# A change to a kernel

A Trainium2 kernel in raw Bass. Each change is traced through the code before it is run; then its result is given, and at the end why.

## The inputs

From the reference program:

~~~python
D_MODEL = 1024
BATCH = 1
SEQ = 256
DEPTH = 1
D_MIX = D_MODEL
POOL_WIDTH = D_MIX // 4
POOL_WINDOWS = (2, 4, 8, 16)
N_POOL_GROUPS = len(POOL_WINDOWS)
POOL_GROUP_DIM = POOL_WIDTH // N_POOL_GROUPS
SSD_WIDTH = D_MIX - POOL_WIDTH
SSD_HEAD_DIM = 64
SSD_HEADS = SSD_WIDTH // SSD_HEAD_DIM
SSD_GROUPS = 4
SSD_HEADS_PER_GROUP = SSD_HEADS // SSD_GROUPS
SSD_STATE = 128
SSD_CONV = 4
SSD_CHUNK = 128
SSD_CONV_DIM = SSD_WIDTH + 2 * SSD_GROUPS * SSD_STATE
IN_PROJ_DIM = POOL_WIDTH + SSD_WIDTH + SSD_CONV_DIM + SSD_HEADS
N_EXPERT_GROUPS = 4
EXPERTS_PER_GROUP = 8
N_EXPERTS = N_EXPERT_GROUPS * EXPERTS_PER_GROUP
TOP_K = 2
EXPERT_FF = 512
MOE_BLOCK = 128
NORM_EPS = 1e-6
MEM_LEN = 256
MLA_NOPE = 128
MLA_ROPE = 64
MLA_V = 128
MLA_HEADS = D_MODEL // MLA_V
MLA_KV_RANK = 256
GLA_HEADS = 4
GLA_DK = D_MODEL // 2 // GLA_HEADS
GLA_DV = D_MODEL // GLA_HEADS
GLA_GATE_RANK = 16
GLA_GATE_NORMALIZER = 16.0
GLA_CHUNK = 64
MEM_HEADS = 4
MEM_DQK = 64
N_BRANCHES = 3
def setup_inputs(seed=0):
    out = dict(first_inputs(seed))
    for name, value in second_inputs(seed + 1).items():
        if name != "x":
            out[name + "_2"] = value
    return out
def setup_inputs(seed=0):
    import zlib
    import numpy as np
    out = dict(_drawn_inputs(seed))
    spreads = {}
    factors = {'conv_b': 2.973,
     'b_group': 8.0,
     'b_router': 3.723,
     'g_mix_2': 3.92,
     'b_gate_2': 27.073,
     'g_ckv_2': 32.594,
     'g_q_nope_2': 35.291,
     'g_k_nope_2': 38.649,
     'g_q_rope_2': 53.38,
     'g_k_rope_2': 47.509,
     'b_gla_gate_2': 25.459,
     'g_gla_out_2': 72.471,
     'g_mem_2': 28.91,
     'g_q_mem_2': 28.091,
     'g_k_mem_2': 22.442,
     'g_ffn_2': 12.485}
    for name, (base, spread) in spreads.items():
        noise = np.random.default_rng([zlib.crc32(name.encode()), seed]).standard_normal(out[name].shape)
        drawn = base * np.exp(spread * noise) if base else spread * noise
        out[name] = __import__('jax').numpy.asarray(drawn.astype(out[name].dtype))
    for name, factor in factors.items():
        out[name] = (out[name] * factor).astype(out[name].dtype)
    return out
~~~

## The kernel

This version passes the check below. Parts that the changes do not touch are left out, as marked.

~~~python
from contextlib import ExitStack
import numpy as np
import concourse.bass as bass
from concourse import mybir
ALU = mybir.AluOpType
ACT = mybir.ActivationFunctionType
AX = mybir.AxisListType
F32 = mybir.dt.float32
F32R = mybir.dt.float32r
I32 = mybir.dt.int32
U32 = mybir.dt.uint32
P = 128
D = 1024
T = 256
TT = T // P
# ... lines 16 to 25 left out
MAXB = NE + 2 * T // SLOTS
MH, NOPE, ROPE, VD, KVR = 8, 128, 64, 128, 256
GH, DK, DV, GRANK = 4, 128, 256, 16
EH, EQ, EV = 4, 64, 256
# ... lines 30 to 47 left out
for _n, _c in (("ident", P), ("tri", P), ("strict", P), ("ones", P), ("seg_mask", P), ("causal", 3 * P),
# ... lines 49 to 53 left out
def constants():
# ... lines 55 to 59 left out
    put("ident", p == f)
# ... lines 61 to 134 left out
class WeightRing:
    def __init__(self, ps, slots, landed):
        self.ps, self.slots, self.landed = ps, slots, landed
        self.n, self.loads, self.taken, self.free_at = len(slots), 0, 0, {}
    def take(self, pe):
# ... lines 140 to 142 left out
        return self.slots[k % self.n]
    def last_use(self, bank_name, k=None):
        self.free_at[self.taken - 1 if k is None else k] = bank_name
    def wait_used(self, eng, k):
        at = self.free_at[k]
        if isinstance(at, tuple):
            eng.wait_ge(*at)
        else:
            self.ps.wait_filled(eng, at)
    def load(self, sp, view, src, need=None):
        k = self.loads
        self.loads += 1
        if k >= self.n:
            self.wait_used(sp, k - self.n)
        if need:
            sp.wait_ge(*need)
        s = k % self.n
        sp.dma_start(view(self.slots[s]), src).then_inc(self.landed[s], 16)
def build(nc, a, out):
    ctx = ExitStack()
    with ctx:
# ... lines 164 to 181 left out
        C = {n: cst[:, x:x + w] for n, (x, w) in CONST_COLS.items()}
        ident, ones = C["ident"], C["ones"]
# ... lines 184 to 191 left out
        kmT = v3(sb("mem_keysT", 2 * T)[:, :], 2)
# ... lines 193 to 201 left out
        work, work_r = twin("work", 14840)
# ... lines 203 to 212 left out
        banks = [ctx.enter_context(nc.psum_tensor(f"bank{i}", [P, 512], F32)) for i in range(8)]
        def flat(v):
            return v.rearrange("p a b -> p (a b)")
# ... lines 216 to 234 left out
        diff = kmT
        r_mem = area(raw_f)
        xtok = v3(r_mem(TT * 1280), TT)
        prevT = v3(r_mem(GROUPS * RPG * HD), GROUPS)
        xdt = v3(hT_sb[:, 0:TT * SSD_W], TT)
        seg2 = [v3(cv_f[:, n * RPG * P:(n + 1) * RPG * P], RPG) for n in range(2)]
        s_mem = area(ring_mem[:, 4 * 4096:5 * 4096])
        segs = [v3(s_mem(RPG * P), RPG) for _ in range(TT * GROUPS)]
        mrow = [s_mem(512) for _ in range(2)]
        t_mem = area(ring_mem[:, 5 * 4096:6 * 4096])
        mem_x = v3(t_mem(TT * D), TT)
        memT = v3(t_mem(KD * T), KD)
        zt = [mem_x[:, t, 0:SSD_W] for t in range(TT)]
        xcd = ce_f[:, 0:SSD_W]
        ybuf = ce_f[:, SSD_W:SSD_W + RPG * HD]
        m3 = area(work[:, TT * D:])
        xeT = v3(m3(KD * P), KD)
        hs = m3(D)
        ge, gt, sT = (m3(4 * P) for _ in range(3))
        osb = m3(D)
        mk, msq = flat(kmT), osb[:, 0:TT * EH * EQ]
        pick = v3(m3(TT * P), TT)
        wr = v3(m3(KD * (EG + NE)), KD)
        acc_f = m3(TT * D)
        acc = v3(acc_f, TT)
        diag = v3(acc_f[:, D:2 * D], 8)
        slot_rows, gate_rows = m3(2 * T), m3(2 * T)
        share_f = m3(2 * T)
        slot_id = m3(P)
        m2 = area(work[:, :], extra)
        ysum, obr = v3(m2(TT * D), TT), v3(m2(TT * D), TT)
        pr_f, pT_f = m2(3 * TT * T), m2(2 * TT * T)
        pr, pT = ([f_[:, n * TT * T:(n + 1) * TT * T] for n in range(m)] for f_, m in ((pr_f, 3), (pT_f, 2)))
        QW = MH * (NOPE + ROPE)
        q = [vm_sb[:, 0:QW], m2(QW)]
        ckv = [v3(c_, 1) for c_ in (vm_sb[:, QW:QW + KVR + ROPE], flat(kmT)[:, 0:KVR + ROPE])]
        used2 = 2 * TT * D + 5 * TT * T + QW
        def branch_area():
            return area(work[:, used2:], extra)
# ... lines 274 to 286 left out
        b0 = area(flat(gv))
        qm = v3(b0(TT * EH * EQ), TT)
        qmT = v3(b0(2 * T), 2)
        qsq = v3(b0(TT * EH * EQ), TT)
# ... lines 291 to 296 left out
        qsqs = [flat(qnT)[:, 0:QW], flat(knT)[:, 0:QW]]
# ... lines 298 to 307 left out
        S = {}
        def ev(name):
            if name not in S:
                S[name] = sem(name)
            return S[name]
# ... lines 313 to 316 left out
        slots = [ring_mem[:, i * 4096:(i + 1) * 4096] for i in range(6)]
        ring = WeightRing(ps, slots[:4], [ev(f"weights_landed_{i}") for i in range(4)])
        low_slots = [ring_mem_r[:, i * 4096:(i + 1) * 4096] for i in range(4)]
        high_slots = [ring_mem_r[:, i * 4096:(i + 1) * 4096] for i in (4, 5)]
        ring2 = WeightRing(ps2, slots[:4], [ev(f"late_weights_landed_{i}") for i in range(4)])
        xw_landed = [ev(f"expert_weights_landed_{i}") for i in range(6)]
# ... lines 323 to 369 left out
        BESIDE = [[("ada", 4), ("mk", 0), ("mk", 1), ("adaT", 4)], [("mv", 0, 0), ("mv", 0, 1), ("ada", 5), ("adaT", 5)],
# ... lines 371 to 377 left out
        FFN_LOAD = len(LATE_A) + 1 + len(LATE_B) + 2
# ... lines 379 to 383 left out
        def _(pe):
            mm = nc.tensor.matmul
            def transposes(ps, name, reader, pieces):
                bank = ps.fill(pe, name, reader)
                for src, col in pieces:
                    n, w = src.shape[0], src.shape[1]
                    last = nc.tensor.transpose(bank[0:w, col:col + n], src, ident[0:n, 0:n])
                ps.full(name, last)
            def all_channels(ps, name, src):
                for j in range(4):
                    transposes(ps, f"{name}{j}", ("dve", "act")[j % 2],
                               [(src[:, t, (2 * j + b) * P:(2 * j + b + 1) * P], b * T + t * P)
# ... lines 396 to 443 left out
            for s_ in range(2, 6):
                wd = IN_SLOTS[s_][1]
                w = cols_of(wd)(ring.take(pe))
                channels_out(ps, f"xb{2 * (s_ - 2)}", "act", hT, w, 0)
                if s_ < 5:
                    channels_out(ps, f"xb{2 * (s_ - 2) + 1}", "act", hT, w, 256)
                    ring.last_use(f"xb{2 * (s_ - 2) + 1}")
# ... lines 451 to 500 left out
            def beside(step):
                for what, n, *t in BESIDE[step]:
# ... lines 503 to 506 left out
                    else:
                        t, part, width, col = (n, 0, 256, 0) if what == "mk" else (
                            t[0], n, (256, 512, 256)[n], 256 if n == 0 else 0)
                        if t == 0 and (what == "mk" or n):
                            mem_w[part] = (cols_of(MEM_SLOTS[part][1])(ring.take(pe)), ring.taken - 1)
                        w, k = mem_w[part]
                        name = f"mk{t}" if what == "mk" else f"mv{n}{t}"
                        bank = ps.fill(pe, name, "dve" if what == "mk" else "act")
# ... lines 515 to 578 left out
            last = mm(bank[0:1, 0:P], be, ident, start=True, stop=True)
            ps.full("experts", last)
            pe.wait_ge(ev("routed"), 1)
            pairs = pe.value_load(meta[0:1, P:P + 1], min_val=4, max_val=MAXB // 2)
            last_pair = pe.value_load(meta[0:1, P + 1:P + 2], min_val=3, max_val=MAXB // 2 - 1)
            gA, gB, hA, hB, tA, tB, oA, oB = banks
            def gather(i):
                pe.wait_ge(ev("slots_picked"), i + 1)
                for k in range(KD):
                    dst = (gA, gB)[k // 4][:, (k % 4) * P:(k % 4) * P + P]
                    for t in range(TT):
                        last = mm(dst, xn[:, t, k * P:k * P + P], pick[:, t, :], start=(t == 0), stop=(t == TT - 1))
                    if k % 4 == 3:
                        last.then_inc(ev("gather_filled"), 1)
            def hidden(i):
# ... lines 594 to 597 left out
                for part in range(2):
                    for b in range(2):
                        pe.wait_ge(xw_landed[3 * b + part], i * 16 + 16)
                    w = [slots[3 * b + part].rearrange("p (k n) -> p k n", k=4) for b in range(2)]
                    for k in range(4):
                        for n, dst in enumerate((hA, hB)):
                            for b in range(2):
                                last = mm(dst[SLOTS * b:SLOTS * b + SLOTS, :],
                                          xeT[:, 4 * part + k, b * SLOTS:b * SLOTS + SLOTS],
                                          w[b][:, k, n * 512:n * 512 + 512], start=(part == 0 and k == 0),
                                          stop=(part == 1 and k == 3))
                            if part and k == 3:
                                last.then_inc(ev("hidden_filled"), 1)
                    if part == 0:
                        last.then_inc(ev("first_halves_used"), 1)
            def hidden_transposes(i):
                pe.wait_ge(ev("hidden_out_by_act"), i + 1)
                pe.wait_ge(ev("hidden_out_by_dve"), i + 1)
                pe.wait_ge(ev("hidden_gated"), i)
                for f in range(8):
                    last = nc.tensor.transpose((tA, tB)[f // 4][:, (f % 4) * P:(f % 4) * P + P], hs[:, f * P:f * P + P],
# ... lines 619 to 630 stand in the diff
                            last = mm(dst[SLOTS * b:SLOTS * b + SLOTS, :], sT[:, f * P + b * SLOTS:f * P + b * SLOTS + SLOTS],
                                      w[b][:, f, n_ * 512:n_ * 512 + 512], start=(f == 0), stop=(f == 3))
                    last.then_inc(ev(("rows_filled_for_act", "rows_filled_for_dve")[n_]), 1)
            def combine(m, t):
                if t == 0:
                    pe.wait_ge(ev("rows_out_by_act"), m + 1)
                    pe.wait_ge(ev("rows_out_by_dve"), m + 1)
                    pe.wait_ge(ev("shares_ready"), m + 1)
                else:
                    pe.wait_ge(ev("parts_added"), m * 4 + 3)
                for n_, dst in enumerate((oA, oB)):
                    mm(dst[:, :], share_f[:, t * P:t * P + P], osb[:, n_ * 512:n_ * 512 + 512], start=True,
                       stop=True).then_inc(ev("parts_filled"), 1)
            for r in ("dve", "act"):
                pe.wait_ge(ps.drained[r], ps.count[r])
# ... lines 646 to 665 stand in the diff
                hidden_transposes(i)
# ... lines 667 to 673 stand in the diff
                bank = ps2.fill(pe, f"s_{name}", "dve")
                for t in range(TT):
                    at, w = ((0, P), (P, T))[t] if causal else (t * T, T)
                    n = len(qs)
                    for m, (qa, ka) in enumerate(zip(qs, ks)):
                        last = mm(bank[:, at:at + w], qa[:, t * P:t * P + P], ka[:, 0:w], start=(m == 0), stop=(m == n - 1))
                ps2.full(f"s_{name}", last)
            def pieces(causal):
                return ((0, 0), (1, 0), (1, 1)) if causal else ((0, 0), (0, 1), (1, 0), (1, 1))
            def softmax_transposes(name, idx, causal):
                pe.wait_ge(ev("probs_ready"), idx + 1)
                transposes(ps2, f"pT_{name}", "act", [(pr[idx % 3][:, n * P:n * P + P], n * P)
                                                     for n in range(len(pieces(causal)))])
            def softmax_values(name, idx, value, width, causal):
                ps2.wait_drained(pe, f"pT_{name}")
                bank = ps2.fill(pe, f"o_{name}", "dve")
                for n, (t, k) in enumerate(pieces(causal)):
                    last = mm(bank[:, t * width:t * width + width], pT[idx % 2][:, n * P:n * P + P], value(k),
                              start=(k == 0), stop=(k == 1 or (causal and t == 0)))
                ps2.full(f"o_{name}", last)
            def attention(heads, args, first, value, width, causal, fill=()):
                for h in range(heads + 2):
                    if h < heads:
                        softmax_products(f"{first + h}", *args(h), causal)
                    if h < len(fill):
                        fill[h]()
                    if h >= 2:
                        softmax_transposes(f"{first + h - 2}", first + h - 2, causal)
                        softmax_values(f"{first + h - 2}", first + h - 2, value(h - 2), width, causal)
            def gate(br, n):
# ... lines 704 to 709 stand in the diff
            for j in range(4):
                ps2.wait_drained(pe, f"h3{j}")
            w = cols_of(256)(ring2.take(pe))
            tokens_out(ps2, "mq", "dve", hT, w, 256)
            ring2.last_use("mqt1")
            for n in range(2):
                gate(2, n)
            pe.wait_ge(ev("mem_q_normed"), 1)
            transposes(ps2, "mqT", "act", [(qm[:, t, b * P:b * P + P], b * T + t * P)
                                           for b in range(2) for t in range(TT)])
            ps2.wait_drained(pe, "mqT")
            def gla_channels(nm, b):
                if b == 0:
                    taken[0] = cols_of(512)(ring2.take(pe))
# ... lines 724 to 727 left out
            attention(EH, lambda h: ([qmT[64 * (h % 2):64 * (h % 2) + 64, h // 2, :]],
                                     [kmT[64 * (h % 2):64 * (h % 2) + 64, h // 2, :]]), 0,
# ... lines 730 to 828 left out
            attention(MH, mla_args, EH, lambda h: lambda k: kv[:, k, h * 256 + P:h * 256 + 256], VD, True)
# ... lines 830 to 848 left out
            for n in range(8):
                wH, wL = parts(n, KD, 512)
                for b in range(2):
                    bank = ps2.fill(pe, f"up{n}{b}", "act")
                    for c in range(2):
                        for j in range(KD):
                            at = (2 * b + c) * P
                            for m, (w_, h_) in enumerate(((wH, hH), (wH, hL), (wL, hH))):
                                last = mm(bank[:, c * T:c * T + T], w_[:, j, at:at + P], h_[:, j, :],
# ... lines 858 to 876 left out
        def _(act):
            do = Chained(act, ev("act_step"))
            A = nc.scalar.activation
            def raise_(name):
                act.sem_inc(ev(name), 1)
            def drain(ps, name, pairs, scale=None, shift=None):
                bank = ps.read(act, name, "act")
                for n, (dst, src) in enumerate(pairs(bank)):
                    sc, sh = (scale[n] if scale else 1.0), (shift[n] if shift else 0.0)
                    ins = A(dst, src, ACT.Identity, bias=sh, scale=sc)
                    if n == len(pairs(bank)) - 1:
# ... lines 888 to 896 left out
            do(A(ctmp, prm[:, 0:8], ACT.Tanh, scale=0.5))
            raise_("c_tanh")
            act.wait_ge(ev("x_loaded"), 16)
            for t in range(TT):
                do(A(hT_sb[:, 0:D], x[:, t, :], ACT.Square, accum_out=ss[:, t:t + 1]))
# ... lines 902 to 910 left out
            for t in range(TT):
                do(A(ring_mem[:, 4 * 4096:4 * 4096 + D], mem_x[:, t, :], ACT.Square, accum_out=ss[:, t:t + 1]))
            raise_("squares")
            act.wait_ge(ev("pads_zeroed"), 1)
            for n in range(4):
# ... lines 916 to 920 left out
                do(A(ce[:, 0:w, :], cv[:, 0:w, :], ACT.Tanh))
                raise_("conv_tanh")
            act.wait_ge(ev("dt_abs"), 1)
            do(A(flat(dta), flat(dta), ACT.Exp, scale=-1.0))
            do(A(flat(dta), flat(dta), ACT.Ln, bias=1.0))
            do(A(nega, alog_b, ACT.Exp))
# ... lines 927 to 931 left out
            do(A(dte, dte, ACT.Exp))
            do(A(eacs, acs[:, 1, :], ACT.Exp))
            raise_("decay_exps")
            def segment_exps(t):
                for g in range(GROUPS):
                    n = t * GROUPS + g
                    act.wait_ge(ev("segment_sums"), n + 1)
                    do(A(segs[n], segs[n], ACT.Exp))
# ... lines 940 to 949 left out
            for t in range(TT):
                do(A(zt[t], z[:, t, :], ACT.Tanh))
# ... lines 952 to 964 left out
            for t in range(TT):
                act.wait_ge(ev("x_updated"), 0 + t + 1)
                do(A(hT_sb[:, 0:D], x[:, t, :], ACT.Square, accum_out=ss[:, t:t + 1]))
# ... lines 968 to 970 left out
            do(A(flat(gtm), flat(gtm), ACT.Exp))
            raise_("group_exps")
            act.wait_ge(ev("top_gap"), 1)
            do(A(e2, v2, ACT.Exp))
            raise_("top_exp")
            act.wait_ge(ev("routed"), 1)
            pairs = act.value_load(meta[0:1, P:P + 1], min_val=4, max_val=MAXB // 2)
            last_pair = act.value_load(meta[0:1, P + 1:P + 2], min_val=3, max_val=MAXB // 2 - 1)
            gA, gB, hA, hB, tA, tB, oA, oB = banks
            PER = 8
            def slots_in(i, lc):
                act.wait_ge(ev("gather_filled"), i * 2 + 1)
                for k in range(4):
                    ins = A(xeT[:, k, :], gA[:, k * P:k * P + P], ACT.Identity, scale=modc[:, 32 + k:33 + k],
                            bias=modc[:, 24 + k:25 + k])
                    if k < 3:
                        lc(ins)
                ins.then_inc(ev("slots_in_by_act"), 1)
            def hidden_out(i):
                act.wait_ge(ev("hidden_filled"), i * 2 + 1)
                A(hs[:, 0:512], hA[:, :], ACT.Identity).then_inc(ev("hidden_out_by_act"), 1)
            def gate_tanh(i):
                act.wait_ge(ev("hidden_transposed"), i * 2 + 1)
                A(ge, tA[:, :], ACT.Tanh, scale=0.5).then_inc(ev("gate_tanhs"), 1)
            def rows_out(m):
                act.wait_ge(ev("rows_filled_for_act"), m + 1)
                act.wait_ge(ev("parts_filled"), m * 4 + 1)
# ... lines 998 to 1014 stand in the diff
            with act.Fori(1, pairs) as i:
                lc = LoopChained(act, ev("act_expert_step"), i, 3)
# ... lines 1017 to 1022 stand in the diff
            raise_("squares")
            for t in range(TT):
                act.wait_ge(ev("x_updated"), 4 + t + 1)
                do(A(hT_sb[:, 0:D], x[:, t, :], ACT.Square, accum_out=ss[:, t:t + 1]))
            raise_("squares")
            to_channels(ps2, "h3", hT, prm[:, ROWS["g_mix"]:ROWS["g_mix"] + 8], None)
            act.wait_ge(ev("angles_ready"), 1)
            do(A(flat(sinv), flat(ang), ACT.Sin))
            do(A(flat(cosv), flat(rn), ACT.Sin))
            raise_("rope_tables")
            def gate_tanhs(name, buf, cols=None):
                act.wait_ge(ev(f"gate_logits_{name}"), 1)
                for t in range(TT):
                    v_ = buf[:, t, :] if cols is None else buf[:, t, cols]
                    do(A(v_, v_, ACT.Tanh, scale=0.5))
                raise_(f"gate_tanhs_{name}")
            gate_tanhs("2", gates2)
            drain(ps2, "mqT", lambda bank: [(flat(qmT), bank[:, :])])
            def attention(heads, first, scale, causal, fill=()):
                for h in range(heads + 2):
                    if h < len(fill):
                        fill[h]()
                    if h >= 2:
                        w = 3 * P if causal else 4 * P
                        drain(ps2, f"pT_{first + h - 2}", lambda bank: [(pT[(first + h - 2) % 2][:, 0:w], bank[:, 0:w])])
                    if h < heads:
                        n = first + h
                        act.wait_ge(ev("scores_maxed"), n + 1)
                        for t in range(TT):
                            at, w = ((0, P), (P, T))[t] if causal else (t * T, T)
                            v_ = pr[n % 3][:, at:at + w]
                            do(A(v_, v_, ACT.Exp, bias=mxs[n % 3][:, t:t + 1], scale=scale,
                                 accum_out=sums[n % 3][:, t:t + 1]))
                        raise_("probs_ready")
            def gla_channels(nm, dst, b, scale):
                drain(ps2, f"{nm}{b}", lambda bank: [(flat(dst)[:, b * 512:b * 512 + 512], bank[:, :])], [scale])
            attention(EH, 0, EQ ** -0.5, False,
                      [lambda nm=nm, dst=dst, b=b, s_=s_: gla_channels(nm, dst, b, s_)
                       for nm, dst, s_ in (("gq", gqT, DK ** -0.5), ("gk", gkT, 1.0)) for b in range(2)])
# ... lines 1062 to 1066 left out
            do(A(flat(lt), flat(lt), ACT.Exp, scale=-1.0))
            do(A(flat(lt), flat(lt), ACT.Ln, bias=1.0))
# ... lines 1069 to 1079 left out
            for j in range(2):
                drain(ps2, f"cum{j}", lambda bank: [(flat(gbT)[:, j * 512:j * 512 + 512], bank[:, :])])
            for lvl in range(1, LEVELS + 2):
                act.wait_ge(ev("level_differences"), lvl)
                do(A(flat(lev), flat(lev), ACT.Exp))
# ... lines 1085 to 1087 left out
            for t, e_ in enumerate((flat(la), flat(lt))):
                do(A(e_, gr[:, t, :], ACT.Tanh))
            raise_("r_tanh")
            drain(ps2, "cross", lambda bank: [(flat(att[2]), bank[:, :])])
            act.wait_ge(ev("gla_summed"), 1)
            for t, sq_ in enumerate((gqT, gkT)):
                do(A(flat(sq_), obr[:, t, :], ACT.Square))
# ... lines 1095 to 1097 left out
            for t in range(TT):
                do(A(qsqs[t], q[t], ACT.Square))
# ... lines 1100 to 1105 left out
            for t in range(TT):
                do(A(v3(ksqs[t], MH), v3(kv[:, t, :], MH)[:, :, 0:NOPE], ACT.Square))
# ... lines 1108 to 1110 left out
            for j in range(4):
                drain(ps2, f"qnT{j}", lambda bank: [(flat(qnT)[:, j * 512:j * 512 + 512], bank[:, :])],
                      [prm[:, ROWS["g_q_nope"]:ROWS["g_q_nope"] + 1]])
            for j in range(2):
                drain(ps2, f"qrT{j}", lambda bank: [(flat(qrT)[:, j * 512:j * 512 + 512], bank[:, :])])
            for j in range(4):
                drain(ps2, f"knT{j}", lambda bank: [(flat(knT)[:, j * 512:j * 512 + 512], bank[:, :])],
                      [prm[:, ROWS["g_k_nope"]:ROWS["g_k_nope"] + 1]])
            attention(MH, EH, (NOPE + ROPE) ** -0.5, True)
            gate_tanhs("0b", gates0, slice(512, 1024))
            to_channels(ps2, "ysT", hT, 0.5, None)
            def high_part(n):
# ... lines 1123 to 1126 left out
                do(A(high_slots[n % 2], slots[k % 4], ACT.Identity))
# ... lines 1128 to 1130 left out
            for t in range(TT):
                act.wait_ge(ev("x_updated"), 6 + t + 1)
                do(A(flat(ysum)[:, 0:D], x[:, t, :], ACT.Square, accum_out=ss[:, t:t + 1]))
            raise_("squares")
            for j in range(4):
                ps2.wait_filled(act, f"h4{j}")
                bank = ps2.banks[ps2.by[f"h4{j}"][0]]
                for b in range(2):
                    c = 2 * j + b
                    do(A(hH[:, c, :], bank[:, b * T:b * T + T], ACT.Identity,
                         scale=prm[:, ROWS["g_ffn"] + c:ROWS["g_ffn"] + c + 1]))
                raise_("ffn_input_high")
            for n in range(8):
                for b in range(2):
# ... lines 1145 to 1148 left out
                    ps2.release(f"up{n}{b}", A(relu[b], bank[:, :], ACT.Relu), act)
                    do(A(flat(aH[n])[:, b * 512:b * 512 + 512], relu[b], ACT.Square))
# ... lines 1151 to 1155 left out
        def _(dve):
# ... lines 1157 to 1159 left out
            def raise_(name):
                dve.sem_inc(ev(name), 1)
# ... lines 1162 to 1165 left out
            def stt(out_, x_, s_, y_, op0, op1):
                return V.scalar_tensor_tensor(out_, x_, s_, y_, op0, op1)
            def rsqrt(dst, n, sums_, width):
                v, w = rt[0][:, 0:n], rt[1][:, 0:n]
                at = 0
                for m, wd in (width if isinstance(width, list) else [(n, width)]):
                    do(ts(v[:, at:at + m], sums_[:, at:at + m], 1.0 / wd, ALU.mult, EPS, ALU.add))
                    at += m
# ... lines 1174 to 1198 left out
            def normalize(dst, src):
# ... lines 1200 to 1202 left out
                for t in range(TT):
                    do(ts(dst[:, t, :], src[:, t, :], rs[:, t:t + 1], ALU.mult))
# ... lines 1205 to 1250 left out
            do(stt(flat(dta), flat(dtr), -1.0, flat(dtr), ALU.mult, ALU.max))
# ... lines 1252 to 1260 left out
            ps.release("acs", V.tensor_copy(flat(acs), bank[:, 0:3 * HEADS]), dve)
# ... lines 1262 to 1277 left out
            def widen(dst, src, by, blocks):
                do(tt(dst[:, blocks, PAD:PAD + T], src[:, blocks, PAD:PAD + T], src[:, blocks, PAD - by:PAD - by + T],
                      ALU.add))
            def group_mean(g, src):
                p0, b = 64 * (g % 2), g // 2
                do(tt(diff[p0:p0 + 64, b, :], src[p0:p0 + 64, b, PAD:PAD + T], prc[p0:p0 + 64, b, :], ALU.mult))
# ... lines 1284 to 1313 left out
            def beside(step):
                for what, n, *t in BESIDE[step]:
                    if what == "adaT":
                        ada_place(n)
                    elif what == "mk":
                        bank = ps.read(dve, f"mk{n}", "dve")
                        ps.release(f"mk{n}", V.tensor_copy(mk[:, n * EH * EQ:(n + 1) * EH * EQ], bank[:, 0:256]), dve)
# ... lines 1321 to 1361 left out
            def head_norm(src, n, width, gain, sq_, t=None):
                do(tt(sq_, src, src, ALU.mult))
                do(V.tensor_reduce(hss[:, 0:n], sq_, AX.X, ALU.add))
                rsqrt(rs[:, 0:n], n, hss[:, 0:n], width)
                do(tt(src, src, over(rs[:, 0:n], width, 2), ALU.mult))
                if gain is not None:
                    do(tt(src, src, over(gain, n, 1), ALU.mult))
# ... lines 1369 to 1404 left out
            for s_, oh in ((sel1, oh1), (sel2, oh2)):
                for t in range(TT):
                    do(tt(s_[:, t, :].rearrange("p (g e) -> p g e", g=EG), over(ohg[:, t, :], EPG, 2),
# ... lines 1408 to 1413 left out
            do(V.tensor_copy(flat(slot_of), bank[:, 0:2 * NE]))
# ... lines 1415 to 1422 left out
            for m in range(5):
                s_, d_ = cum[m % 2], cum[(m + 1) % 2]
                do(tt(d_[:, NE:], s_[:, NE:], s_[:, NE - 2 ** m:2 * NE - 2 ** m], ALU.add))
# ... lines 1426 to 1435 left out
            for s_, dst in ((sel1, dest[0]), (sel2, dest[1])):
                do(tt(v3(wide, TT), s_, slot_of, ALU.mult))
# ... lines 1438 to 1448 left out
            pairs = dve.value_load(meta[0:1, P:P + 1], min_val=4, max_val=MAXB // 2)
            last_pair = dve.value_load(meta[0:1, P + 1:P + 2], min_val=3, max_val=MAXB // 2 - 1)
            gA, gB, hA, hB, tA, tB, oA, oB = banks
            def choose_slots(i, lc):
                if i is not None:
                    dve.wait_ge(ev("gather_filled"), i * 2)
                for t in range(TT):
                    lc(ts(pick[:, t, :], slot_id, dest[0][:, t:t + 1], ALU.is_equal))
                    ins = stt(pick[:, t, :], slot_id, dest[1][:, t:t + 1], pick[:, t, :], ALU.is_equal, ALU.add)
                    lc(ins)
                lc(ts(slot_id, slot_id, float(P), ALU.add))
                dve.sem_inc(ev("slots_picked"), 1)
            def slots_in(i, lc):
                dve.wait_ge(ev("gather_filled"), i * 2 + 2)
                for k in range(4, 8):
                    ins = ts(xeT[:, k, :], gB[:, (k - 4) * P:(k - 4) * P + P], modc[:, 32 + k:33 + k], ALU.mult,
                             modc[:, 24 + k:25 + k], ALU.add)
                    if k < 7:
                        lc(ins)
                ins.then_inc(ev("slots_in_by_dve"), 1)
            def hidden_out(i):
                dve.wait_ge(ev("hidden_filled"), i * 2 + 2)
                V.tensor_copy(hs[:, 512:1024], hB[:, :]).then_inc(ev("hidden_out_by_dve"), 1)
            def gate(i, lc):
                dve.wait_ge(ev("gate_tanhs"), i + 1)
                lc(stt(gt, ge, 1.0, tA[:, :], ALU.add, ALU.mult))
                dve.wait_ge(ev("hidden_transposed"), i * 2 + 2)
                stt(sT, gt, 0.5, tB[:, :], ALU.mult, ALU.mult).then_inc(ev("hidden_gated"), 1)
            def rows_out(m):
                dve.wait_ge(ev("rows_filled_for_dve"), m + 1)
                dve.wait_ge(ev("parts_filled"), m * 4 + 1)
                V.tensor_copy(osb[:, 512:1024], oB[:, :]).then_inc(ev("rows_out_by_dve"), 1)
            def shares(lc):
                lc(stt(share_f, slot_rows, slot_col, gate_rows, ALU.is_equal, ALU.mult))
                lc(ts(slot_col, slot_col, float(P), ALU.add))
                tt(share_f[:, 0:T], share_f[:, 0:T], share_f[:, T:2 * T], ALU.add).then_inc(ev("shares_ready"), 1)
            def add_parts(m, t):
                if t == 0:
                    dve.wait_ge(ev("parts_added"), m * 4 + 1)
                for n_, src in enumerate((oA, oB)):
                    dve.wait_ge(ev("parts_filled"), m * 4 + (2 * t + n_ + 2))
                    dst = acc[:, t, n_ * 512:n_ * 512 + 512]
                    tt(dst, src[:, :], dst, ALU.add).then_inc(ev("parts_added"), 1)
            def spread_columns():
                for n, col in enumerate([c_[:, t:t + 1] for c_ in (dest[0], dest[1], gate1, gate2) for t in range(TT)]):
                    do(ts(diag[:, n, :], ident, col, ALU.mult), spread)
# ... lines 1495 to 1501 stand in the diff
                dve.wait_ge(ev("norm_rows_loaded"), 96)
                head_norm(heads(mk, EQ), TT * EH, EQ, G_KM, heads(msq, EQ))
                raise_("mem_keys_normed")
# ... lines 1505 to 1525 stand in the diff
            choose_slots(None, lead)
            slots_in(0, lead)
            turn(0, lead, True)
            with dve.Fori(1, pairs) as i:
                lc = LoopChained(dve, ev("dve_expert_step"), i, 2 + 5 + 1 + 3)
                turn(i, lc, False)
                lc.end()
            rows_out(last_pair)
            shares(lead)
            add_parts(last_pair, 0)
            add_parts(last_pair, 1)
            dve.wait_ge(ev("parts_added"), pairs * 4 + 1)
            for t in range(TT):
                do(tt(acc[:, t, :], acc[:, t, :], g2b[:, :], ALU.mult))
# ... lines 1540 to 1573 left out
            head_norm(heads(flat(qm), EQ), TT * EH, EQ, G_QM, heads(flat(qsq), EQ))
# ... lines 1575 to 1583 left out
            def add_gated_branch(buf, first=False):
                for t in range(TT):
                    if first:
# ... lines 1587 to 1591 left out
            def attention(n_heads, first, scale, causal, width):
                for h in range(n_heads + 2):
                    if h < n_heads:
                        n = first + h
                        bank = ps2.read(dve, f"s_{n}", "dve")
                        if n >= 3:
                            ps2.wait_filled(dve, f"pT_{n - 3}")
                        if causal:
                            ps2.release(f"s_{n}", tt(pr[n % 3][:, 0:3 * P], bank[:, 0:3 * P], C["causal"], ALU.add), dve)
                            do(V.tensor_reduce(mxs[n % 3][:, 0:1], pr[n % 3][:, 0:P], AX.X, ALU.max))
                            do(V.tensor_reduce(mxs[n % 3][:, 1:2], pr[n % 3][:, P:3 * P], AX.X, ALU.max))
                        else:
                            ps2.release(f"s_{n}", V.tensor_copy(pr[n % 3], bank[:, :]), dve)
# ... lines 1605 to 1607 left out
                    if h >= 2:
                        n = first + h - 2
# ... lines 1610 to 1614 left out
            attention(EH, 0, EQ ** -0.5, False, EV)
# ... lines 1616 to 1622 left out
            do(stt(flat(lt), flat(la), -1.0, flat(la), ALU.mult, ALU.max))
            raise_("log_arg")
            do(ts(flat(la), flat(la), 0.0, ALU.min))
            dve.wait_ge(ev("log_done"), 1)
            do(tt(flat(la), flat(la), flat(lt), ALU.subtract))
            do(ts(flat(la), flat(la), 1.0 / 16.0, ALU.mult))
            raise_("log_decays")
            for t in range(TT):
                bank = ps2.read(dve, f"lvl0{t}", "dve")
                ps2.release(f"lvl0{t}", tt(att[t], v3(bank[:, :], GH), over(ident, GH, 1), ALU.mult), dve)
# ... lines 1633 to 1669 left out
            for t, e_ in enumerate((flat(la), flat(lt))):
# ... lines 1671 to 1677 left out
            for t, sq_ in enumerate((gqT, gkT)):
                do(V.tensor_reduce(hss[:, t * GH:(t + 1) * GH], heads(flat(sq_), DV), AX.X, ALU.add))
# ... lines 1680 to 1688 left out
            def rotate(dst, src, t, n):
                c_, s_ = over(cosv[:, t, :], n, 1), over(sinv[:, t, :], n, 1)
                tmp = nsq[:, 0:n * NI].rearrange("p (n c) -> p n c", n=n)
                a_, b_ = src[:, :, 0:NI], src[:, :, NI:ROPE]
                do(tt(dst[:, :, 0:NI], a_, c_, ALU.mult))
                do(tt(tmp, b_, s_, ALU.mult))
                do(tt(dst[:, :, 0:NI], dst[:, :, 0:NI], tmp, ALU.subtract))
                do(tt(dst[:, :, NI:ROPE], a_, s_, ALU.mult))
# ... lines 1697 to 1705 left out
            for part, (lo, w) in enumerate(((0, NOPE), (NOPE, ROPE))):
                for t in range(TT):
                    at = (part * TT + t) * MH
                    do(V.tensor_reduce(hss[:, at:at + MH], v3(qsqs[t], MH)[:, :, lo:lo + w], AX.X, ALU.add))
# ... lines 1710 to 1726 left out
            attention(MH, EH, (NOPE + ROPE) ** -0.5, True, VD)
# ... lines 1728 to 1732 left out
            def low_part(n):
                dve.wait_ge(ev("high_parts"), n + 1)
                at = (FFN_LOAD + n) % 4
                do(tt(low_slots[at], slots[at], high_slots[n % 2].bitcast(F32), ALU.subtract))
# ... lines 1737 to 1759 left out
            for n in range(8):
                for b in range(2):
                    dve.wait_ge(ev("ffn_high"), 2 * n + b + 1)
                    do(tt(relu[b], relu[b], relu[b], ALU.mult))
                    high = flat(aH[n])[:, b * 512:b * 512 + 512].bitcast(F32)
                    do(tt(flat(aL[n])[:, b * 512:b * 512 + 512], relu[b], high, ALU.subtract))
# ... lines 1766 to 1776 left out
        def _(pool):
            def rows_of(dst, src, name):
                pool.dma_start(dst, src.partition_broadcast(P)).then_inc(ev(name), 16)
# ... lines 1780 to 1791 left out
            pool.dma_start(flat(prc), a["pool_table"]).then_inc(ev("pool_table_loaded"), 16)
# ... lines 1793 to 1818 left out
        def _(sp):
            sp.dma_start(cst[:, :], a["const"]).then_inc(ev("constants_loaded"), 16)
            def load_rows(name, src, rows):
                sp.dma_start(prm_rows[ROWS[name]:ROWS[name] + rows, 0:P], src).then_inc(ev("param_rows_loaded"), 16)
# ... lines 1823 to 1833 left out
            sp.dma_start(prm_rows[0:48, P:2 * P],
                         a["b_ada"][0].rearrange("(k p) -> k p", p=P)).then_inc(ev("param_rows_loaded"), 16)
            sp.dma_start(x, a["x"][0].rearrange("(t p) d -> p t d", p=P)).then_inc(ev("x_loaded"), 16)
            for n in ADA1:
                ring.load(sp, cols_of(512), k_rows(w_ada, slice(n * 512, n * 512 + 512)))
            for n in IN_ORDER:
                c0, w = IN_SLOTS[n]
                ring.load(sp, cols_of(w), k_rows(w_in, slice(c0, c0 + w)))
            for step in BESIDE:
                for what, n, *t in step:
                    if what == "ada":
                        ring.load(sp, cols_of(512), k_rows(w_ada, slice(n * 512, n * 512 + 512)))
                    elif (what, n) == ("mk", 0) or (what == "mv" and n and t == [0]):
                        c0, w = MEM_SLOTS[n]
                        ring.load(sp, cols_of(w), k_rows(w_mkv, slice(c0, c0 + w)))
            for n in range(2):
                ring.load(sp, cols_of(512), k_rows(w_out, slice(n * 512, n * 512 + 512)))
            def load_w13(part, es, wait=None):
                for b, e in es:
                    if wait:
                        wait(3 * b + part)
# ... lines 1855 to 1867 stand in the diff
                    ps.wait_filled(sp, last_of[slot])
            ps.wait_drained(sp, "yd7")
            ps.wait_filled(sp, "adaT11")
            ps.wait_filled(sp, "mv21")
            for b_e in ((1, 0), (0, NE - 1)):
                load_w13(0, [b_e], ring_free)
                load_w13(1, [b_e], ring_free)
                load_w2([b_e], ring_free)
            sp.wait_ge(ev("routed"), 1)
            pairs = sp.value_load(meta[0:1, P:P + 1], min_val=4, max_val=MAXB // 2)
            last = sp.value_load(meta[0:1, P + 1:P + 2], min_val=3, max_val=MAXB // 2 - 1)
            def expert_of(block):
                return sp.value_load(meta[0:1, block:block + 1] if isinstance(block, int)
                                     else meta[0:1, bass.ds(block, 1)], min_val=0, max_val=NE - 1)
            es = [(b, expert_of(2 + b)) for b in range(2)]
            sp.wait_ge(ev("first_halves_used"), 1)
            load_w13(0, es)
            sp.wait_ge(ev("hidden_filled"), 2)
            load_w13(1, es)
            with sp.Fori(2, pairs) as i:
                old, es = ([(b, expert_of(i * 2 + (n + b))) for b in range(2)] for n in (-2, 0))
                sp.wait_ge(ev("first_halves_used"), i)
                load_w13(0, es)
                sp.wait_ge(ev("hidden_filled"), i * 2)
# ... lines 1892 to 1904 stand in the diff
                ring2.load(sp, cols_of(w), k_rows(w_in2, slice(c0, c0 + w)))
            for n in range(2):
                ring2.load(sp, cols_of(512), k_rows(w_o2, slice(n * 512, n * 512 + 512)))
            for n in range(8):
                ring2.load(sp, cols_of(512), k_rows(w_up, slice(n * 512, n * 512 + 512)))
            for n in range(8):
                ring2.load(sp, cols_of(D, 4), w_down[n * 512:n * 512 + 512, :].rearrange("(k p) n -> p k n", p=P))
            sp.wait_ge(ev("output_ready"), 4)
            sp.dma_start(out[0].rearrange("(t p) d -> p t d", p=P), x).then_inc(ev("output_written"), 16)
            sp.wait_ge(ev("output_written"), 16)
_INS = ["x", "c", "w_ada", "b_ada", "w_in", "w_pool", "pool_scale", "conv_w", "conv_b", "dt_bias", "a_log",
        "d_skip", "ssd_norm_w", "w_out", "w_group", "b_group", "w_router", "b_router", "w13", "w2",
        "final_norm_w", "mem_2", "positions_2", "g_mix_2", "w_in_2", "b_gate_2", "g_ckv_2", "w_ukv_2",
        "g_q_nope_2", "g_k_nope_2", "g_q_rope_2", "g_k_rope_2", "w_gla_gate_2", "b_gla_gate_2", "g_gla_out_2",
# ... lines 1919 to 1934 left out
~~~

## The check

Each version is built for the chip and then run in the instruction-level simulator with its race detector on. The run must end, and the outputs must be finite and agree with the reference within bounds. A version can fail by a data race, a semaphore race, a deadlock, NaN or inf, wrong values, a read of memory that it has not written, or a refusal by the build. The simulator fills memory that was never written with NaN and refuses most reads of bytes that still belong to an earlier tile.

## Change 1, to the kernel above

~~~diff
--- before.py
+++ after.py
@@ -619,12 +619,13 @@
                                                ident)
                     if f % 4 == 3:
                         last.then_inc(ev("hidden_transposed"), 1)
-            def rows_out(m):
+            def rows_out(m, at_end=False):
                 pe.wait_ge(ev("hidden_gated"), m + 1)
                 pe.wait_ge(ev("parts_added"), m * 4 + 1)
-                for b in range(2):
-                    pe.wait_ge(xw_landed[3 * b + 2], m * 16 + 16)
-                w = [slots[3 * b + 2].rearrange("p (k n) -> p k n", k=4) for b in range(2)]
+                at = [3 * b + (0 if at_end else 2) for b in range(2)]
+                for s_ in at:
+                    pe.wait_ge(xw_landed[s_], m * 16 + (32 if at_end else 16))
+                w = [slots[s_].rearrange("p (k n) -> p k n", k=4) for s_ in at]
                 for n_, dst in enumerate((oA, oB)):
                     for f in range(4):
                         for b in range(2):
@@ -646,20 +647,13 @@
             pe.sem_inc(ev("parts_filled"), 1)
             gather(0)
             hidden(0)
+            hidden_transposes(0)
+            gather(1)
             for n, dst in enumerate((oA, oB)):
                 pe.wait_ge(ev("columns_spread"), 4 * n + 4)
                 for m in range(4):
                     last = mm(dst[:, m * P:m * P + P], ones, diag[:, 4 * n + m, :], start=True, stop=True)
                 last.then_inc(ev("lead_filled"), 1)
-            hidden_transposes(0)
-            pe.wait_ge(ev("mem_keys_normed"), 1)
-            pe.wait_ge(ev("slot_rows_out"), 1)
-            for b in range(2):
-                for t in range(TT):
-                    last = nc.tensor.transpose(oA[:, b * T + t * P:b * T + t * P + P],
-                                               mk[:, t * EH * EQ + b * P:t * EH * EQ + b * P + P], ident)
-            last.then_inc(ev("lead_filled"), 1)
-            gather(1)
             with pe.Fori(1, pairs) as i:
                 hidden(i)
                 rows_out(i - 1)
@@ -667,7 +661,14 @@
                 combine(i - 1, 0)
                 gather(i + 1)
                 combine(i - 1, 1)
-            rows_out(last_pair)
+            rows_out(last_pair, True)
+            pe.wait_ge(ev("mem_keys_normed"), 1)
+            pe.wait_ge(ev("hidden_gated"), pairs)
+            for b in range(2):
+                for t in range(TT):
+                    last = nc.tensor.transpose(tA[:, b * T + t * P:b * T + t * P + P],
+                                               mk[:, t * EH * EQ + b * P:t * EH * EQ + b * P + P], ident)
+            last.then_inc(ev("mem_keys_transposed"), 1)
             combine(last_pair, 0)
             combine(last_pair, 1)
             def softmax_products(name, qs, ks, causal):
@@ -704,6 +705,7 @@
                 w = cols_of(512)(ring2.take(pe))
                 tokens_out(ps2, f"gate{br}{n}", "dve", hT, w, 512)
                 ring2.last_use(f"gate{br}{n}t1")
+            pe.wait_ge(ev("mem_keys_out"), 1)
             pe.wait_ge(ev("parts_added"), pairs * 4 + 1)
             pe.wait_ge(ev("x_normed"), 3)
             all_channels(ps2, "h3", xn)
@@ -998,17 +1000,14 @@
                 A(osb[:, 0:512], oA[:, :], ACT.Identity).then_inc(ev("rows_out_by_act"), 1)
             def turn(i, lc, first):
                 hidden_out(i)
+                if not first:
+                    rows_out(i - 1)
+                gate_tanh(i)
+                slots_in(i + 1, lc)
                 if first:
                     act.wait_ge(ev("lead_filled"), 2)
                     lc(A(gate_rows, oB[:, :], ACT.Identity))
-                else:
-                    rows_out(i - 1)
-                gate_tanh(i)
-                if first:
-                    act.wait_ge(ev("lead_filled"), 3)
-                    lc(A(flat(kmT), oA[:, :], ACT.Identity))
                     act.sem_inc(ev("lead_out"), 1)
-                slots_in(i + 1, lc)
             lead = Chained(act, ev("act_lead_step"))
             slots_in(0, lead)
             turn(0, lead, True)
@@ -1017,6 +1016,8 @@
                 turn(i, lc, False)
                 lc.end()
             rows_out(last_pair)
+            act.wait_ge(ev("mem_keys_transposed"), 1)
+            A(flat(kmT), tA[:, :], ACT.Identity).then_inc(ev("mem_keys_out"), 1)
             for t in range(TT):
                 act.wait_ge(ev("x_updated"), 2 + t + 1)
                 do(A(hT_sb[:, 0:D], x[:, t, :], ACT.Square, accum_out=ss[:, t:t + 1]))
@@ -1495,7 +1496,6 @@
                 do(V.tensor_copy(slot_col, C["row_id"]))
                 dve.wait_ge(ev("lead_filled"), 1)
                 do(V.tensor_copy(slot_rows, oA[:, :]))
-                raise_("slot_rows_out")
                 dve.wait_ge(ev("lead_filled"), 2)
                 do(V.memset(acc_f, 0.0))
             def norm_memory_keys():
@@ -1505,21 +1505,19 @@
             G_QR, G_KR, G_QM, G_KM = (rows2[:, 256 + 64 * n:320 + 64 * n] for n in range(4))
             def turn(i, lc, first):
                 hidden_out(i)
-                if first:
-                    spread_columns()
-                else:
+                if not first:
                     rows_out(i - 1)
                     shares(lc)
                 choose_slots(i + 1, lc)
-                if first:
-                    norm_memory_keys()
                 gate(i, lc)
                 if not first:
                     add_parts(i - 1, 0)
                 slots_in(i + 1, lc)
                 if first:
+                    spread_columns()
                     dve.wait_ge(ev("lead_out"), 1)
                     dve.sem_inc(ev("parts_added"), 1)
+                    norm_memory_keys()
                 else:
                     add_parts(i - 1, 1)
             lead = Chained(dve, ev("dve_lead_step"))
@@ -1855,13 +1853,14 @@
                     src = w13[bass.ds(e, 1), part * 512:part * 512 + 512, :]
                     sp.dma_start(slots[3 * b + part].rearrange("p (k n) -> p k n", k=4),
                                  src.rearrange("e (k p) n -> (e p) k n", p=P)).then_inc(xw_landed[3 * b + part], 16)
-            def load_w2(es, wait=None):
+            def load_w2(es, wait=None, slot=2):
                 for b, e in es:
+                    at = 3 * b + slot
                     if wait:
-                        wait(3 * b + 2)
+                        wait(at)
                     src = w2[bass.ds(e, 1), :, :]
-                    sp.dma_start(slots[3 * b + 2].rearrange("p (k n) -> p k n", k=4),
-                                 src.rearrange("e (k p) n -> (e p) k n", p=P)).then_inc(xw_landed[3 * b + 2], 16)
+                    sp.dma_start(slots[at].rearrange("p (k n) -> p k n", k=4),
+                                 src.rearrange("e (k p) n -> (e p) k n", p=P)).then_inc(xw_landed[at], 16)
             last_of = {n % 4: name for n, name in sorted(ring.free_at.items())}
             def ring_free(slot):
                 if slot in last_of:
@@ -1892,13 +1891,13 @@
                 load_w13(1, es)
                 sp.wait_ge(ev("rows_filled_for_dve"), i - 1)
                 load_w2(old)
-            sp.wait_ge(ev("rows_filled_for_dve"), last)
-            load_w2([(b, expert_of(last * 2 + b)) for b in range(2)])
+            sp.wait_ge(ev("first_halves_used"), pairs)
+            load_w2([(b, expert_of(last * 2 + b)) for b in range(2)], slot=0)
             for n, (c0, w) in enumerate(LATE_A):
                 need = None
                 if n < 4:
-                    need = [(ev("first_halves_used"), pairs), (ev("hidden_filled"), pairs * 2),
-                            (ev("rows_filled_for_dve"), pairs), (ev("first_halves_used"), pairs)][n]
+                    need = [(ev("rows_filled_for_dve"), pairs), (ev("hidden_filled"), pairs * 2),
+                            (ev("rows_filled_for_dve"), last), (ev("rows_filled_for_dve"), pairs)][n]
                 ring2.load(sp, cols_of(w), k_rows(w_in2, slice(c0, c0 + w)), need)
             ring2.load(sp, cols_of(2048, 2), w_ukv.rearrange("(k p) n -> p k n", p=P))
             for c0, w in LATE_B:
~~~

### Trace

1. Hunks in diff order.
   - PE `rows_out` gains `at_end`: slots 0 and 3 instead of 2 and 5, waiting on `xw_landed[0]` and `[3]` at `m * 16 + 32`.
   - PE lead: `hidden_transposes(0)` and `gather(1)` move ahead of the `ones` x `diag` products into oA/oB. The memory-key transposes and the `slot_rows_out` wait leave the lead.
   - PE tail: memory keys are transposed into tA after `rows_out(last_pair, True)`, raising `mem_keys_transposed`. Before `h3` there is a new wait on `mem_keys_out`.
   - ACT `turn`: `gate_rows` is copied last. The `kmT` copy moves to the tail, reading tA.
   - DVE: `slot_rows_out` is removed. `spread_columns()` moves behind `slots_in(1)`, and `norm_memory_keys()` moves behind the `parts_added` increment.
   - SP: the last w2 pair goes to slots 0 and 3. The needs of the first four `LATE_A` loads change.

2. Last w2 load, counts. Take pairs = 4, last = 3. By pair 3, slot 0 has received w13 part 0 four times, so `xw_landed[0]` is 64. The w2 load makes 80. PE waits for `3 * 16 + 32` = 80, which matches. With pairs = N the figures are 16N + 16 on both sides. Could w2 overwrite a w13 half still in use? SP waits `first_halves_used >= pairs`, and that increment rides on the last part-0 matmul of `hidden(pairs-1)`, in which both b = 0 and b = 1 are finished. The Trainium skill states that matmuls complete in program order, so slots 0 and 3 are free.

3. Reloads behind it. Late load 0 (slot 0) and load 3 (slot 3) wait `rows_filled_for_dve >= pairs`, raised by the last matmul of the final `rows_out`. Load 1 (slot 1) waits `hidden_filled >= 2 * pairs`, which is the end of part 1. Load 2 (slot 2) waits `rows_filled_for_dve >= last`. The SP loop at i = pairs-1 loads w2 for pair pairs-2 (`n = -2` gives block 2i-2), and `rows_out(pairs-2)` brings the count to pairs-1 = last. All four close.

4. Does the lead deadlock?
   - PE does `gather(0)`, `hidden(0)`, `hidden_transposes(0)`, then `gather(1)`, which needs `slots_picked >= 2`.
   - DVE reaches `choose_slots(1)` straight after `hidden_out(0)`; it waits `gather_filled >= 2`, raised by `gather(0)`.
   - DVE `gate(0)` needs `gate_tanhs` 1 and `hidden_transposed` 2, both available. ACT `slots_in(1)` needs `gather_filled` 3, and DVE's needs 4, both from `gather(1)`.
   - DVE then spreads the columns, PE fills oA and oB (`lead_filled` 1, 2), ACT copies `gate_rows` and raises `lead_out`, and DVE raises `parts_added` to 1.
   No cycle appears in the printed waits.

5. Are oA and oB safe when `rows_out(0)` overwrites them? PE waits `parts_added >= 1`. DVE raises it after copying `slot_rows` from oA and after `lead_out`, which follows ACT's copy from oB. The memset of `acc_f`, which holds `diag`, follows `lead_filled` 2. The removed `slot_rows_out` wait served only the old key transposes in oA. The bodies of the chaining helpers are left out, but these copies go through them in both orders.

6. tA at the tail. The last DVE read of tA is in `gate(pairs-1)`, whose final operation makes `hidden_gated` equal to pairs; PE waits for exactly that. ACT's tanh read precedes it through `gate_tanhs`. Transposes into tA use columns 0..511 in fp32, one 2 KiB bank. ACT copies tA to `flat(kmT)` after `mem_keys_transposed`, so PE has also finished reading `mk`, the same bytes. PE holds the `h3` banks until `mem_keys_out`. This closes.

7. Moved `norm_memory_keys()`. Which bytes does it touch?
   - It calls `head_norm(heads(mk, EQ), ..., heads(msq, EQ))`, and `msq` is `osb[:, 0:TT * EH * EQ]` = `osb[:, 0:512]`.
   - Inside, `tt(sq_, src, src, ALU.mult)` writes these columns and `tensor_reduce` reads them.
   - ACT's expert copy `A(osb[:, 0:512], oA[:, :], ACT.Identity)` writes exactly the same columns.
   Is the first such ACT write, `rows_out(0)` in turn 1, ordered behind the norm?

8. Waits ahead of that ACT write:
   - `rows_filled_for_act >= 1` and `parts_filled >= 1`. The latter is PE's own `sem_inc` from the lead.
   - `rows_filled_for_act` 1 comes from PE `rows_out(0)`, which waits `hidden_gated >= 1`, `parts_added >= 1`, and the w2 landings.
   - `hidden_gated` 1 is raised in DVE `gate(0)`, now earlier than the norm.
   - `parts_added` 1 is raised by `dve.sem_inc(ev("parts_added"), 1)`, the line directly before `norm_memory_keys()`.
   So both DVE signals precede the norm in DVE's program.

9. Can another path carry the order?
   - ACT `hidden_out(1)` waits `hidden_filled >= 3`, so PE must run `hidden(1)`. Its operands come from `slots_in(1)`, which DVE finished before `spread_columns()`. Four opening lines of `hidden` are left out, but its inputs and the previous drains of hA/hB are all first-turn events before the norm.
   - `mem_keys_normed`, raised after the norm, is waited on only at PE's tail, after the whole loop.
   - `hidden_out_by_dve` 2, `hidden_gated` 2 and DVE's other turn-1 signals after the norm are needed only by PE `hidden_transposes(1)` and later, behind `rows_out(0)`.
   - Weight loads in SP's loop hang on PE events.
   No printed wait makes ACT's write follow DVE's square and reduction. In the old order the norm stood before `gate(0)`, so `hidden_gated` 1 and `parts_added` 1 both covered it.

10. Size of the window. `hidden(1)` has 64 matmuls of 512 columns before `rows_out(0)`, while the norm is a short run of small DVE operations, so values may well come out right in time. That is elapsed time and not a dependency: DVE may also be held at `dve.wait_ge(ev("norm_rows_loaded"), 96)` inside the norm while PE and ACT proceed. Write-write and read-write pairs on `osb[:, 0:512]` stay unordered.

11. `mk` itself is untouched by the loop, and its PE read waits `mem_keys_normed`. The loop's chained counters use separate semaphores. These places add no fault.

12. Weighing: slot reuse, counts, bank reuse and the tail close. The unordered scratch `msq` against ACT's first `osb` copy is present whatever the timing, for a detector that follows semaphores. Wrong values would need ACT's write to land before the norm has finished with `msq`. The forecast is a data race on SBUF between DVE's norm and ACT's `rows_out(0)`.

Verdict before the run: it fails with a data race (chance of passing: 8 in 100).

### Result

The version failed with a data race.

~~~text
RaceCondition: Single-core race (core 0)
WRITE(work) without proper synchronization with prior op READ(work) which is DVE instruction #342, but this WRITE is only synchronized with DVE instructions through #340.
Prior Instruction I-4965 : DVE TensorReduce wait:S[dve_step]>=249 out=[dt.float32@small_set+989:[[1100, 128], [1, 8]]] in=[dt.float32@work_set+5632:[[14840, 128], [64, 8], [1, 64]]] op=AluOpType.add axis=AxisListType.X  update:S[dve_step]++1
Current Instruction I-3497 : ACT Activation wait:S[parts_filled]>=R[Activation_tmp_3494] out=[dt.float32@work_set+5632:[[14840, 128], [1, 512]]] in=[dt.float32@bank6_set:[[512, 128], [1, 512]], 0, 1, 0] func=ActivationFunctionType.Identity  update:S[rows_out_by_act]++1
~~~

## Trying a fix

Steps 7 to 9 found this. The prior read is the norm's DVE `TensorReduce` over `msq`; the current write is ACT's `rows_out` into `osb[:, 0:512]`, both at `work_set+5632`. A repair can make a signal in ACT's path follow the norm; `parts_added` keeps the norm late.

~~~diff
--- before.py
+++ after.py
@@ -1517,6 +1517,6 @@
                     spread_columns()
                     dve.wait_ge(ev("lead_out"), 1)
+                    norm_memory_keys()
                     dve.sem_inc(ev("parts_added"), 1)
-                    norm_memory_keys()
                 else:
                     add_parts(i - 1, 1)
~~~

PE's `rows_out(0)` waits `parts_added` 1, which now follows the norm, and ACT's copy waits `rows_filled_for_act` 1 behind it. No count changes. The norm waits only on `norm_rows_loaded`, likely raised by independent loads, so no cycle appears. The left-out chaining helper should complete the norm before the increment, as for `mem_keys_normed`. The remaining risk is a fault in the tail or the slot reuse that this race hid. Chance of passing: 86 in 100.

The patched version passed the check.

The run confirms that holding `parts_added` 1 back until the norm is done removes the race and closes no cycle; it was not run on a chip. The patch cures the fault and gives up the overlap of the norm with PE's `rows_out(0)`. An ACT wait on `mem_keys_normed` before its first `rows_out` would be another place (not run). "The norm waits only on `norm_rows_loaded`" is false: the message shows `S[dve_step]>=249` too. The chaining helper and the loads behind `norm_rows_loaded` were guessed from left-out lines.

## Why change 1 failed

The deciding rule, shown by the message, is that one engine's write must be ordered after another engine's earlier read of the same bytes by a chain of waits. The Trainium skill's architecture page calls unsynced concurrent access to the same memory a real hazard, so a chip can be harmed: an overlap could corrupt the key norms or the expert rows (not run). Before the change the norm stood ahead of `gate(i, lc)`, so PE's wait on `hidden_gated`, before the matmuls that ACT waits for, covered it.

The trace in hindsight. The forecast was right. Steps 7 to 9 decided it.

Step 1 is false in "The needs of the first four `LATE_A` loads change": load 1 keeps `(ev("hidden_filled"), pairs * 2)`, so three of the four change. The finding does not rest on this.

Step 10 is false in "`hidden(1)` has 64 matmuls of 512 columns". The loops give 2 parts × 4 k × 2 n × 2 b = 32. The finding does not use this number.

Step 10's view that values may well come out right in time is a guess. Step 9 partly rested on the left-out opening of `hidden`; the message confirms that nothing there ordered the pair. Step 5 left the chaining helpers unseen. The patched version keeps the norm behind `gate(0)` and `slots_in(1)`, and keeps the slot, bank and count changes, so none of these trips the check.

To carry over. When a block is moved past a semaphore increment, list every buffer it touches, scratch aliases included, and check that each other engine's next access to those bytes (in PSUM, to the same bank and quadrant) that conflicts with the block (at least one of the two is a write; in PSUM two reads conflict too) still waits, directly or through other engines, on something raised after the block.
